# A change to a kernel

A Trainium2 kernel in raw Bass. Each change is traced through the code before it is run; then its result is given, and at the end why.

## The inputs

From the reference program:

~~~python
D_MODEL = 1024
BATCH = 1
SEQ = 512
DEPTH = 1
DEC_BATCH = 8
DEC_SEQ = 4
PAST_LEN = 2048
PAGE_SIZE = 128
HEAD_DIM = 64
N_Q_HEADS = 16
N_KV_HEADS = 2
GQA_GROUP = N_Q_HEADS // N_KV_HEADS
WINDOW = 128
ROPE_THETA = 10000.0
POOL_WIDTH = D_MODEL
POOL_WINDOWS = (2, 4, 8, 16)
N_POOL_GROUPS = len(POOL_WINDOWS)
POOL_GROUP_WIDTH = POOL_WIDTH // N_POOL_GROUPS
POOL_STATE_LEN = max(POOL_WINDOWS) - 1
N_EXPERT_GROUPS = 4
EXPERTS_PER_GROUP = 8
N_EXPERTS = N_EXPERT_GROUPS * EXPERTS_PER_GROUP
TOP_K_INNER = 2
D_EXPERT = 512
MOE_BLOCK = 128
RMS_EPS = 1e-6
Q_W = N_Q_HEADS * HEAD_DIM
KV_W = N_KV_HEADS * HEAD_DIM
OFF_K = Q_W
OFF_V = OFF_K + KV_W
OFF_U = OFF_V + KV_W
OFF_GA = OFF_U + POOL_WIDTH
OFF_GP = OFF_GA + D_MODEL
IN_W = OFF_GP + D_MODEL
kernel_name = 'hybrid_swa_sink_pool_hmoe_step'
_drawn_inputs = setup_inputs
def setup_inputs(seed: int = 0) -> dict:
    key = jax.random.key(seed)
    ks = jax.random.split(key, 24)
    L = DEPTH
    C = POOL_GROUP_WIDTH
    nrm = lambda k, shape, scale: jax.random.normal(k, shape, jnp.float32) * scale
    return {
        'x_prompt': nrm(ks[0], (BATCH, SEQ, D_MODEL), 1.0),
        'x_sample': nrm(ks[1], (DEC_BATCH, DEC_SEQ, D_MODEL), 1.0),
        'cache_k': nrm(ks[2], (L, DEC_BATCH, WINDOW, N_KV_HEADS, HEAD_DIM), 1.0),
        'cache_v': nrm(ks[3], (L, DEC_BATCH, WINDOW, N_KV_HEADS, HEAD_DIM), 1.0),
        'state_pool': nrm(ks[4], (L, DEC_BATCH, POOL_STATE_LEN, POOL_WIDTH), 1.0),
        'norm_mix_g': 1.0 + nrm(ks[5], (L, D_MODEL), 0.05),
        'w_in': nrm(ks[6], (L, D_MODEL, IN_W), D_MODEL ** -0.5),
        'q_norm_g': 1.0 + nrm(ks[7], (L, HEAD_DIM), 0.05),
        'k_norm_g': 1.0 + nrm(ks[8], (L, HEAD_DIM), 0.05),
        'attn_sinks': nrm(ks[9], (L, N_Q_HEADS), 1.0),
        'w_attn_branch': nrm(ks[10], (L, Q_W, D_MODEL), Q_W ** -0.5),
        'pool_mix_w': nrm(ks[11], (L, N_POOL_GROUPS, C, C), C ** -0.5),
        'pool_scale': 1.0 + nrm(ks[12], (L, POOL_WIDTH), 0.1),
        'w_pool_branch': nrm(ks[13], (L, POOL_WIDTH, D_MODEL), POOL_WIDTH ** -0.5),
        'w_out': nrm(ks[14], (L, D_MODEL, D_MODEL), D_MODEL ** -0.5),
        'norm_ffn_g': 1.0 + nrm(ks[15], (L, D_MODEL), 0.05),
        'w_route_group': nrm(ks[16], (L, D_MODEL, N_EXPERT_GROUPS), D_MODEL ** -0.5),
        'b_route_group': nrm(ks[17], (L, N_EXPERT_GROUPS), 0.01),
        'w_route_expert': nrm(ks[18], (L, D_MODEL, N_EXPERTS), D_MODEL ** -0.5),
        'b_route_expert': nrm(ks[19], (L, N_EXPERTS), 0.01),
        'w_expert_gate': nrm(ks[20], (L, N_EXPERTS, D_MODEL, D_EXPERT), D_MODEL ** -0.5),
        'w_expert_up': nrm(ks[21], (L, N_EXPERTS, D_MODEL, D_EXPERT), D_MODEL ** -0.5),
        'w_expert_down': nrm(ks[22], (L, N_EXPERTS, D_EXPERT, D_MODEL), D_EXPERT ** -0.5),
    }
def setup_inputs(seed=0):
    import zlib
    import numpy as np
    out = dict(_drawn_inputs(seed))
    spreads = {}
    factors = {'q_norm_g': 3.873, 'attn_sinks': 4.606, 'b_route_group': 6.363, 'b_route_expert': 5.149}
    for name, (base, spread) in spreads.items():
        noise = np.random.default_rng([zlib.crc32(name.encode()), seed]).standard_normal(out[name].shape)
        drawn = base * np.exp(spread * noise) if base else spread * noise
        out[name] = __import__('jax').numpy.asarray(drawn.astype(out[name].dtype))
    for name, factor in factors.items():
        out[name] = (out[name] * factor).astype(out[name].dtype)
    return out
~~~

## The kernel

This version passes the check below. Parts that the changes do not touch are left out, as marked.

~~~python
from contextlib import ExitStack
import numpy as np
import concourse.bass as bass
from concourse import mybir
ALU = mybir.AluOpType
ACT = mybir.ActivationFunctionType
AX_X = mybir.AxisListType.X
F32 = mybir.dt.float32
BF16 = mybir.dt.bfloat16
U32 = mybir.dt.uint32
I32 = mybir.dt.int32
P = 128
D = 1024
KD = D // P
SEQ = 512
DEC_B, DEC_S = 8, 4
DEC = DEC_B * DEC_S
T = SEQ + DEC
NT = 5
ROWS = [P, P, P, P, DEC]
HALF = T // 2
PAST_LEN = 2048
HD = 64
NKV, NI = 2, 8
# ... lines 25 to 30 left out
NG, EG = 4, 8
NE = NG * EG
DE = 512
JX, JH = D // P, DE // P
C = 64
# ... lines 36 to 42 left out
ORDER = [4, 0, 1, 2, 3]
# ... lines 44 to 46 left out
CONST = {}
# ... lines 48 to 51 left out
    CONST[_name] = (_at, _n)
    _at += _n
NCONST = _at
# ... lines 55 to 95 left out
def build(nc, a, o):
    with ExitStack() as ctx:
        def sb(name, shape, dt=F32):
            return ctx.enter_context(nc.sbuf_tensor(name, shape, dt))
        def sem(name):
            return ctx.enter_context(nc.semaphore(name))
        const = sb("const", [P, NCONST])
        cbf = sb("cbf", [P, 2 * P], BF16)
        g_mix = sb("g_mix", [P, KD])
        g_ffn = sb("g_ffn", [P, 2, KD])
# ... lines 106 to 113 left out
        stat = sb("stat", [P, 3, NT])
# ... lines 115 to 118 left out
        arena = sb("arena", [P, ARENA])
        def split(v, shape):
            if len(shape) == 1:
                return v
            names = "abcd"[:len(shape)]
            return v.rearrange(f"p ({' '.join(names)}) -> p {' '.join(names)}", **dict(zip(names, shape)))
        def area(at, *shape):
            n = int(np.prod(shape))
            assert at + n <= ARENA
            return split(arena[:, at:at + n], shape)
# ... lines 129 to 152 left out
        u_decT = area(47616, KD, DEC)
        x_cols = [area(19584 + t * D, KD, ROWS[t]) for t in range(NT)]
        x_first = [area(27200 + t * D, D) for t in range(NT)]
        rot = area(11968, 4, NT, HD)
        g_qk = area(13248, 2, HD)
        x_sq = area(13376, D)
# ... lines 159 to 164 left out
        kcT = area(7616, DEC_B, P + DEC)
        vc_rows = area(8896, DEC_B, P)
        probs = [area(at, 2048) for at in (11968, 23936)]
        probsT = [area(at, 512) for at in (14016, 14528, 25984, 26496)]
# ... lines 169 to 178 stand in the diff
        dec_x2T = area(49280, KD, DEC)
        CHUNK_AT = [19584 + 4096 * c for c in range(7)] + [0, 4096, 15232]
        EARLY = 7
        x_rows = [area(8192 + s * D, D) for s in range(2)]
        y_rows = [area(10240 + s * D, D) for s in range(2)]
        xT = [area(13568 + s * 512, JX, C) for s in range(2)]
# ... lines 185 to 187 left out
        LIST, LIST_END = 50304, 50688
        part_logits = area(LIST, NT - 1, NG + NE)
        OV = 11264
        one_hot_bf = sb("one_hot_bf", [P, NT, NE], BF16)
# ... lines 192 to 197 left out
        list_i = sb("list_i", [C, NE], U32)
# ... lines 199 to 203 left out
        ps = ctx.enter_context(nc.psum_tensor("ps", [P, 8, 512], F32))
        def cc(name, *shape):
            at, n = CONST[name]
            return split(const[:, at:at + n], shape or (n,))
        ident = cc("ident")
        before_bf, ones_bf = (cbf[:, n * P:(n + 1) * P] for n in range(2))
# ... lines 210 to 275 left out
        out_ready = sem("out_ready")
        x2_ready = sem("x2_ready")
# ... lines 278 to 281 left out
        turned = sem("turned")
# ... lines 283 to 288 left out
        hn_ready = sem("hn_ready")
        logit_ready = sem("logit_ready")
        gexp_ready = sem("gexp_ready")
        choice_ready = sem("choice_ready")
        count_ready = sem("count_ready")
        hit_ready = sem("hit_ready")
        list_ready = sem("list_ready")
# ... lines 296 to 301 stand in the diff
        item_own = sem("item_own")
        xe_ready = sem("xe_ready")
        xe_taken = sem("xe_taken")
# ... lines 305 to 316 left out
        y_start = [sem(f"y_start{t}") for t in range(NT)]
# ... lines 318 to 345 left out
        def blocks(n):
            at = entry_words(entry(n))
# ... lines 348 to 372 left out
        at = [SCRATCH]
        def take(*shape):
            n = int(np.prod(shape))
            at[0] += n
            assert at[0] <= SCRATCH_END
            return area(at[0] - n, *shape)
        logits = take(NG + NE)
        g_tmp, g_pen = take(NG), take(NG)
        allowed, e_tmp = take(NG, EG), take(NG, EG)
        wide = take(2, NE)
# ... lines 383 to 389 stand in the diff
            return half_no(j, 1)
# ... lines 391 to 397 stand in the diff
            return 3 * NE - 1 if e == NE - 1 else 3 * e + 4
        chunk_of = {}
        for e in range(NE):
            chunk_of[up_no(e, 0)], chunk_of[up_no(e, 1)], chunk_of[down_no(e)] = (0, e), (1, e), (2, e)
        def w_up(n):
            return area(CHUNK_AT[n % N_CHUNK], JX // 2, 2, DE)
        def w_down(n):
            return area(CHUNK_AT[n % N_CHUNK], JH, D)
# ... lines 406 to 409 left out
        def _(sp):
# ... lines 411 to 418 left out
            sp.dma_start(const[:, 0:NFIRST], a["const"][:, 0:NFIRST]).then_inc(ident_in, 16)
# ... lines 420 to 427 left out
            sp.dma_start(x_first[3], a["x"][3 * P:SEQ, :]).then_inc(x_in[3], 16)
            for q in range(4):
                sp.dma_start(x_first[4][DEC * q:DEC * (q + 1), :], a["x"][SEQ:, :]).then_inc(x_in[4], 16)
            sp.dma_start(const[:, NFIRST:], a["const"][:, NFIRST:]).then_inc(const_in, 16)
# ... lines 432 to 434 left out
            sp.dma_start(r_bias[:, 0:NG], a["b_group"].partition_broadcast(P)).then_inc(const_in, 16)
            sp.dma_start(r_bias[:, NG:], a["b_expert"].partition_broadcast(P)).then_inc(const_in, 16)
# ... lines 437 to 443 left out
            sp.dma_start(uT[:, :, UP + SEQ:], a["state_T"]).then_inc(state_in, 16)
# ... lines 445 to 462 left out
            for kk in range(2):
                sp.dma_start(w_out[kk], a["w_out"][kk]).then_inc(wo_in, 16)
            sp.dma_start(w_route[:, :, 0:NG], k_major(a["w_group"])).then_inc(route_in, 16)
            sp.dma_start(w_route[:, :, NG:], k_major(a["w_expert"])).then_inc(route_in, 16)
# ... lines 467 to 473 stand in the diff
                if part < 2:
                    sp.dma_start(w_up(n), a["w_gu"][expert_at(e), part]).then_inc(chunk_in[n % N_CHUNK], 16)
                else:
                    sp.dma_start(w_down(n), a["w_ed"][expert_at(e)]).then_inc(chunk_in[n % N_CHUNK], 16)
            def start_y(j):
                t = ORDER[j]
                sp.wait_ge(x2_ready, last_half(j) + 1)
                sp.dma_start(o["y"][t * P:t * P + ROWS[t], :], x[t][0:ROWS[t], :]).then_inc(y_start[t], 16)
            sp.wait_ge(unit_merged, 8)
            for n in range(2):
                load_chunk(n)
# ... lines 485 to 504 stand in the diff
                sp.wait_ge((ga_used, gu_ready, dn_ready)[part], e + 1)
                load_chunk(n)
# ... lines 507 to 520 left out
        def _(pool):
# ... lines 522 to 537 left out
            pool.dma_start(o["ks"][:, WIN - DEC_S:, :], k_rows[0:DEC, 4, :]).then_inc(kv_out, 16)
            pool.dma_start(o["vs"][:, WIN - DEC_S:, :], v_rows[0:DEC, 4, :]).then_inc(kv_out, 16)
# ... lines 540 to 543 left out
            pool.dma_start(o["up_T"], uT[:, :, UP + SEQ - UP:UP + SEQ]).then_inc(nu_out, 16)
            pool.tensor_copy(split(u_decT.rearrange("p k n -> p (k n)"), (KD, DEC_B, DEC_S)),
                             uT[:, :, UP + SEQ:].rearrange("p k (b u) -> p k b u", b=DEC_B)[:, :, :, UP:]).then_inc(u_dec_copied, 1)
            pool.wait_ge(u_dec_copied, 1)
            pool.dma_start(o["us_T"], u_decT).then_inc(nu_out, 16)
            for j, t in enumerate(ORDER[:NT - 1]):
                pool.wait_ge(hn_ready, j + 1)
                pool.dma_start(hn_rows[t * P:t * P + ROWS[t], :], xn[j % 2][0:ROWS[t], :]).then_inc(hn_out[j % 2], 16)
            def gather_x(index, s):
                pool.indirect_dma_start(
                    out=x_rows[s][0:C, :], out_offset=None, in_=hn_rows,
                    in_offset=bass.IndirectOffsetOnAxis(ap=index, axis=0),
                    bounds_check=T - 1, oob_is_err=False).then_inc(x_full[s], 16)
            def add_y(index, s):
                pool.indirect_dma_start(
                    out=o["y"], out_offset=bass.IndirectOffsetOnAxis(ap=index, axis=0),
                    in_=y_rows[s][0:C, :], in_offset=None, compute_op=ALU.add,
                    bounds_check=T - 1, oob_is_err=False).then_inc(y_out[s], 16)
# ... lines 562 to 575 stand in the diff
                if e >= 4:
                    for q in range(2):
                        pool.wait_ge(y_taken[q], e - 3)
                    add_y(list_i[:, e - 4:e - 3], e % 2)
            pool.wait_ge(item_ready, 1)
            n_item = pool.value_load(n_item_i[0:1, 0:1], min_val=0, max_val=NOV)
            with pool.If(n_item > 0):
                pool.wait_ge(y_out[1], 16 * (NE // 2))
                with pool.Fori(0, n_item) as i:
# ... lines 585 to 588 left out
                    gather_x(item_list_i[:, :], 0)
# ... lines 590 to 594 left out
        def _(act):
# ... lines 596 to 598 left out
            def root(t):
                act.wait_ge(x_in[t], 16 if t < NT - 1 else 64)
                act.activation(x_sq, x_first[t], ACT.Square, accum_out=stat[:, 0, t:t + 1]).then_inc(ssq_ready, 1)
# ... lines 602 to 606 left out
            for n in range(3 * NT):
# ... lines 608 to 623 left out
                elif u == 0:
                    act.wait_ge(zeros_set, 4)
                    for v in range(NKV):
                        rows = slice(64 + 32 * v, 96 + 32 * v)
# ... lines 628 to 649 left out
            def take_c12(n):
                m, bank = tiles_of(n)[0], banks(n)[0]
                act.wait_ge(prod_ready, done[(n, "3")])
                if kind(n) == U:
# ... lines 654 to 656 left out
                    copy(split(uT[:, m, UP + SEQ:], (DEC_B, USEG))[:, :, UP:],
                         split(ps[:, bank, SEQ - HALF:HALF], (DEC_B, DEC_S))).then_inc(c12_act, 1)
# ... lines 659 to 690 left out
            def take_heads(i):
                act.wait_ge(o_ready, i + 1)
                if i == DECODE:
                    out = attnT[:, :, SEQ:].rearrange("p i (b s) -> p b i s", s=DEC_S)
                    copy(out, split(ps[:, 5, 0:256], (DEC_B, NI, DEC_S))).then_inc(o_taken, 1)
                    return
                b, g = group(i)[0:2]
                copy(attnT[:, 4 * g:4 * g + 4, b * P:(b + 1) * P], split(ps[:, 5, :], (4, P))).then_inc(o_taken, 1)
# ... lines 699 to 769 left out
            def square(j, c):
                t = ORDER[j]
                r, cols = ROWS[t], slice(0, D) if j == 0 else slice(c * 512, (c + 1) * 512)
                act.wait_ge(x2_ready, half_no(j, c) + 1)
# ... lines 774 to 776 left out
            def root2(j):
# ... lines 778 to 782 left out
                act.activation(stat[0:r, 1, t:t + 1], ssq[0:r, 0 if j == 0 else 1, t:t + 1], ACT.Sqrt,
                               bias=eps[0:r, :] if j == 0 else half_ms[0:r, t:t + 1], scale=1.0 / D).then_inc(root2_ready, 1)
            def take_turned(h):
                act.wait_ge(turned, h + 1)
                above(act, logit_ready, h - 1)
                if h == 0:
                    copy(dec_x2T, split(ps[:, 4, 0:KD * DEC], (KD, DEC))).then_inc(x2T_taken, 1)
                    return
                copy(x2T[(h - 1) % 2], split(ps[:, 4, :], (4, P))).then_inc(x2T_taken, 1)
            def normalised(j):
# ... lines 793 to 795 left out
                act.activation(xn[j % 2][0:r, :], x[t][0:r, :], ACT.Copy, scale=stat[0:r, 2, t:t + 1]).then_inc(hn_ready, 1)
# ... lines 797 to 803 left out
            for j in range(1, NT):
                square(j, 1)
                root2(j)
                if j < NT - 1:
                    take_turned(half_no(j, 1))
                normalised(j)
            act.wait_ge(choice_ready, NT)
            act.activation(g_exp, g_diff, ACT.Exp)
            act.activation(e_exp, e_diff, ACT.Exp).then_inc(gexp_ready, 1)
            def take_hidT(e, s):
                act.wait_ge(hidT_ready, e + 1)
                copy(hidT[s], split(ps[:, 4 + s, 0:JH * C], (JH, C))).then_inc(hidT_taken, 1)
# ... lines 816 to 823 left out
            def step(e, k, half):
                s = k % 2
                take_hidT(e - 1, 1 - s)
                do_silu(e, s)
# ... lines 828 to 833 stand in the diff
            with act.Fori(1, STEPS) as it:
                for k in range(1, 1 + UNROLL):
                    step(it * UNROLL + k, k, it * (UNROLL // 2) + k // 2)
# ... lines 837 to 847 left out
        def _(dve):
# ... lines 849 to 853 left out
            def over(v, n):
                return v.unsqueeze(2).to_broadcast((v.shape[0], v.shape[1], n))
            def across(v, n):
                return v.unsqueeze(1).to_broadcast((v.shape[0], n, v.shape[1]))
            tt, ts, stt = dve.tensor_tensor, dve.tensor_scalar, dve.scalar_tensor_tensor
            dve.wait_ge(g_in, 16)
            def gained(t):
                r, at = ROWS[t], t * P
                dve.wait_ge(xT_in[t], 16)
                tt(hU[:, :, at:at + r], x_cols[t], over(g_mix[:], r), ALU.mult).then_inc(hT_ready, 1)
            def inverse(t):
                dve.wait_ge(root_ready, t + 1)
                dve.reciprocal(stat[:, 2, t:t + 1], stat[:, 1, t:t + 1]).then_inc(rstd_ready, 1)
# ... lines 867 to 890 left out
                dve.tensor_copy(before_bf, cc("before"))
# ... lines 892 to 896 left out
            def scale_hT(t):
                r, at = ROWS[t], t * P
                dve.wait_ge(rb_ready, 1)
                rb = ps[:, 2 + t // 4, (t % 4) * P:(t % 4) * P + r]
                tt(hT[:, :, at:at + r], hU[:, :, at:at + r], across(rb, KD), ALU.mult).then_inc(hT_scaled, 1)
# ... lines 902 to 907 left out
            def last_sums(b, at):
                dve.wait_ge(tsum_ready, at + 2)
                tt(b["t2"], b["22"], b["t1"], ALU.subtract).then_inc(tsum_ready, 1)
                dve.wait_ge(tsum_ready, at + 3)
                tt(b["t4"], b["21"], b["t2"], ALU.subtract).then_inc(tsum_ready, 1)
            def take_rotT(n):
                u, t = n // NT, tile_of[n]
                r, at = ROWS[t], t * P
# ... lines 916 to 997 left out
            def gated(n, m, h, value):
                cols = slice(h * HALF, (h + 1) * HALF)
# ... lines 1000 to 1005 left out
            def take_c22(n):
# ... lines 1007 to 1010 left out
                if kind(n) == U:
# ... lines 1012 to 1014 left out
                    tt(split(uT[:, m, UP + SEQ:], (DEC_B, USEG))[:, :, UP:], split(xx[:, SEQ - HALF:], (DEC_B, DEC_S)),
                       split(y[:, SEQ - HALF:], (DEC_B, DEC_S)), ALU.add).then_inc(c22_taken, 1)
# ... lines 1017 to 1073 left out
            def maxima(i, v):
                dve.wait_ge(s_ready, i + 1)
                if i == DECODE:
                    link(dve.memset(d_probs[:, :, 160:256], 0.0))
                    tt(d_probs[:, :, 0:160], ps[:, 0:4, 0:160], cc("dec_mask", 4, 160), ALU.add).then_inc(s_taken, 1)
# ... lines 1079 to 1081 left out
                    ts(d_stat[:, 2, :], d_stat[:, 0, :], dec_sink[:, 0:1], None, ALU.add).then_inc(nmax_ready, 1)
                    return
                s, (b, g, w, tiles) = i % 2, group(i)
                p, cols = probs[s][:, 4 * v * w:4 * (v + 1) * w], slice(4 * v, 4 * v + 4)
                tt(split(p, (2, 2, w)), ps[:, 2 * v:2 * v + 2, 0:2 * w].rearrange("p b (i k) -> p b i k", i=2),
                   cc("band")[:, 2 * P - w:].unsqueeze(1).unsqueeze(1).to_broadcast((P, 2, 2, w)), ALU.add).then_inc(s_taken, 1)
# ... lines 1088 to 1090 left out
                tt(a_stat[:, s, 2, cols], a_stat[:, s, 0, cols], neg_sink[:, g, v, :], ALU.subtract).then_inc(nmax_ready, 1)
            def normalise(i, v):
                dve.wait_ge(exp_ready, first_half[i] + v + 1)
                if i == DECODE:
# ... lines 1095 to 1097 left out
                    tt(d_probs[:, :, 0:160], d_probs[:, :, 0:160], over(d_stat[:, 1, :], 160), ALU.mult).then_inc(p_ready, 1)
                    return
                s, w, cols = i % 2, group(i)[2], slice(4 * v, 4 * v + 4)
                link(tt(a_stat[:, s, 1, cols], a_stat[:, s, 1, cols], a_stat[:, s, 3, cols], ALU.add))
                dve.reciprocal(a_stat[:, s, 1, cols], a_stat[:, s, 1, cols]).then_inc(inv_ready, 1)
# ... lines 1103 to 1113 left out
            dve.tensor_copy(kcT[:, :, P:], kT[:, SEQ:].unsqueeze(1).to_broadcast((P, DEC_B, DEC))).then_inc(own_keys, 1)
# ... lines 1115 to 1158 left out
            def add_out(j, c):
                t = ORDER[j]
                r, h = ROWS[t], half_no(j, c)
                dve.wait_ge(x_again[t], 16)
# ... lines 1163 to 1169 stand in the diff
                ins.then_inc(x2_ready, 1)
            def half_mean(j):
                t = ORDER[j]
                r = ROWS[t]
                dve.wait_ge(ssq2_ready, half_no(j, 0) + 1)
                ts(half_ms[0:r, t:t + 1], ssq[0:r, 0, t:t + 1], 1.0 / D, EPS, ALU.mult, ALU.add).then_inc(half_ms_ready, 1)
            def inverse2(j):
                t = ORDER[j]
                r = ROWS[t]
                dve.wait_ge(root2_ready, j + 1)
                dve.reciprocal(stat[0:r, 2, t:t + 1], stat[0:r, 1, t:t + 1]).then_inc(rstd2_ready, 1)
            def choice(j):
                t = ORDER[j]
                r = ROWS[t]
                lg, g_t, pen, allow, e_t = (v[0:r] for v in (logits, g_tmp, g_pen, allowed, e_tmp))
                gm, gb, m1, b1, m2, b2 = (v[0:r, :] for v in (g_max, g_best, e_max1, e_best1, e_max2, e_best2))
                gl, el = lg[:, 0:NG], split(lg[:, NG:], (NG, EG))
                g_rank, e_rank = cc("group_rank")[0:r, :], split(cc("expert_rank")[0:r, :], (NG, EG))
                hots = [pick[0:r, c, t, 1, :].rearrange("p (e g) -> p g e", g=NG) for c in range(2)]
# ... lines 1189 to 1191 left out
                if j > 0:
                    base = part_logits[0:r, t, :]
                    link(stt(base, base, stat[0:r, 2, t:t + 1], r_bias[0:r, :], ALU.mult, ALU.add))
                dve.wait_ge(logit_ready, last_half(j) + 1)
                stt(lg, ps[0:r, 6, t * 36:(t + 1) * 36], stat[0:r, 2, t:t + 1], base, ALU.mult, ALU.add)\
# ... lines 1197 to 1199 left out
                link(stt(g_t, gl, gm, g_rank, ALU.is_equal, ALU.mult))
                link(dve.tensor_reduce(gb, g_t, AX_X, ALU.max))
                link(ts(pen, g_t, gb, NEVER, ALU.not_equal, ALU.mult))
                link(tt(allow, el, over(pen, EG), ALU.add))
                link(dve.tensor_reduce(m1, flat_allow, AX_X, ALU.max))
                link(stt(e_t, allow, m1, e_rank, ALU.is_equal, ALU.mult))
                link(dve.tensor_reduce(b1, flat_e, AX_X, ALU.max))
                link(ts(hots[0], e_t, b1, None, ALU.is_equal))
                link(stt(allow, hots[0], NEVER, allow, ALU.mult, ALU.add))
                link(dve.tensor_reduce(m2, flat_allow, AX_X, ALU.max))
                link(stt(e_t, allow, m2, e_rank, ALU.is_equal, ALU.mult))
                link(dve.tensor_reduce(b2, flat_e, AX_X, ALU.max))
                link(ts(hots[1], e_t, b2, None, ALU.is_equal))
                ts(g_diff[0:r, t, :], gl, gm, None, ALU.subtract)
# ... lines 1214 to 1229 stand in the diff
            link(dve.memset(e_diff, 0.0))
            add_out(0, 0)
            inverse2(0)
# ... lines 1233 to 1239 left out
            for j in range(1, NT):
                add_out(j, 1)
                if j == 1:
                    dve.wait_ge(logit_ready, NT)
                    dve.tensor_copy(part_logits, split(ps[:, 6, 36 * NT:36 * (2 * NT - 1)], (NT - 1, NG + NE))).then_inc(first_logits, 1)
                    dve.wait_ge(first_logits, 1)
                if j == NT - 1:
                    dve.wait_ge(turned, last_half(j) + 1)
                    dve.tensor_copy(x2T[1], split(ps[:, 4, :], (4, P))).then_inc(x2T_last, 1)
                inverse2(j)
                if j > 1:
# ... lines 1251 to 1256 stand in the diff
            link(dve.tensor_reduce(g_share, g_exp, AX_X, ALU.add))
            link(dve.reciprocal(g_share, g_share))
            link(ts(w_second, e_exp, 1.0, None, ALU.add))
            link(dve.reciprocal(w_second, w_second))
            link(tt(w_first, g_share, w_second, ALU.mult))
            link(tt(w_second, w_first, e_exp, ALU.mult))
            for c, w in enumerate((w_first, w_second)):
                ins = tt(pick[:, c, :, 1, :], pick[:, c, :, 1, :], over(w, NE), ALU.mult)
            ins.then_inc(hit_ready, 1)
            dve.wait_ge(list_ready, 2)
            link(dve.tensor_copy(list_w[:], ps[0:C, 4, 0:NE]))
            dve.wait_ge(count_ready, 1)
            link(dve.tensor_copy(count[:], ps[:, 7, 256:256 + NE]))
            def exclusive_sum(out, v, cum):
                link(dve.memset(cum[0][:, 0:NE], 0.0))
                link(dve.memset(cum[1][:, 0:NE], 0.0))
                link(dve.tensor_copy(cum[0][:, NE:], v))
                n, s = 1, 0
                while n < NE:
# ... lines 1276 to 1284 stand in the diff
                    .then_inc(hid_ready, 1)
            def take_y(e, s, turn):
                dve.wait_ge(dn_ready, e + 1)
# ... lines 1288 to 1290 left out
            def column(table, e):
                return table[0:C, e:e + 1] if isinstance(e, int) else table[0:C, bass.ds(e, 1)]
            def step(e, k, half, last=False):
                s = k % 2
                hidden(e, s, column(list_w, e))
                if not last:
                    take_x(e + 1, 1 - s)
                if not isinstance(e, int) or e > 0:
                    take_y(e - 1, 1 - s, half - (1 - s))
            def list_items():
                at = [LIST]
                def take(*shape):
                    n = int(np.prod(shape))
                    at[0] += n
                    return area(at[0] - n, *shape)
                more, before, base = (take(NE) for _ in range(3))
                cums = [take(2 * NE) for _ in range(2)]
                steps, total = take(NOV), take(1)
                assert at[0] <= LIST_END
                for t in range(2, NT):
                    dve.wait_ge(y_start[t], 16)
                edges_at = CONST["cos"][0]
                edges = split(const[:, edges_at:edges_at + NE * 8], (NE, 8))
                sel, tmp = (area(OV + c * NOV * NE, NOV, NE) for c in range(2))
                link(tt(edges, over(count[:], 8), across(cc("chunk_edge"), NE), ALU.is_gt))
                link(dve.tensor_reduce(more, edges, AX_X, ALU.add))
                exclusive_sum(before, more, cums)
                link(ts(base, before, -float(C), float(C), ALU.mult, ALU.add))
                link(tt(sel, over(cc("item"), NE), across(before, NOV), ALU.is_ge))
                link(tt(before, before, more, ALU.add))
                link(tt(tmp, over(cc("item"), NE), across(before, NOV), ALU.is_lt))
                link(tt(sel, sel, tmp, ALU.mult))
                for c, v in enumerate((cc("expert_id"), base)):
                    link(tt(tmp, sel, across(v, NOV), ALU.mult))
                    link(dve.tensor_reduce(item[:, c, :], tmp, AX_X, ALU.add))
                link(ts(steps, cc("item"), float(C), None, ALU.mult))
                link(tt(item[:, 1, :], item[:, 1, :], steps, ALU.add))
# ... lines 1328 to 1334 stand in the diff
                step(k, k, k // 2)
            with dve.Fori(1, STEPS) as it:
                for k in range(1, 1 + UNROLL):
# ... lines 1338 to 1340 left out
            def list_item(i):
# ... lines 1342 to 1344 left out
                for c in range(2):
                    ts(item_rank[:, c, :], rank[:, c, :], chunk, None, ALU.subtract).then_inc(item_own, 1)
                    dve.wait_ge(item_own, i * N_ITEM + (c * 2 + 1))
                    tt(hit[:, c], across(cc("place"), NT), over(item_rank[:, c, :], C), ALU.is_equal).then_inc(item_own, 1)
                dve.wait_ge(item_own, i * N_ITEM + 4)
                dve.sem_inc(hit_ready, 1)
                dve.wait_ge(list_ready, i + 3)
                for c, out in enumerate((item_list_i, item_list_w)):
                    stt(item_tmp[:], cc("expert_id")[0:C, :], item[0:C, 0, bass.ds(i, 1)],
                        ps[0:C, 0, c * NE:(c + 1) * NE], ALU.is_equal, ALU.mult).then_inc(item_own, 1)
# ... lines 1355 to 1357 left out
                    ts(out[:], item_row[:], float(NOBODY) if c == 0 else 0.0, None, ALU.add).then_inc(item_own, 1)
# ... lines 1359 to 1370 left out
        def _(pe):
            mm, transpose = pe.matmul, pe.transpose
            def rotT(n):
# ... lines 1374 to 1379 left out
                if u == 0:
                    transpose(ps[:, n % 2, 0:r], k_rows[0:r, t, :], ident[0:r, 0:r]).then_inc(rotT_ready, 1)
# ... lines 1382 to 1423 left out
            def product(n, q):
# ... lines 1425 to 1462 left out
                for k in range(4):
                    ins = mm(out, w[:, k, :], tokens[:, k, :], start=k == 0 and q in "127", stop=k == 3,
                             skip_group_check=q not in "127")
# ... lines 1466 to 1480 left out
            def scores(i):
# ... lines 1482 to 1484 left out
                if i == DECODE:
                    pe.wait_ge(cache_in, 32)
                    pe.wait_ge(own_keys, 1)
                    for v in range(NKV):
                        rows = slice(64 * v, 64 * v + 64)
# ... lines 1490 to 1497 left out
                for j in range(4):
                    for v in range(NKV):
                        rows = slice(64 * v, 64 * v + 64)
# ... lines 1501 to 1503 left out
            def probsT_turn(k):
# ... lines 1505 to 1510 left out
                for j in range(4):
                    if i == DECODE:
                        rows = d_probs[:, 2 * kb + j // 2, (j % 2) * P:(j % 2 + 1) * P]
                    else:
                        rows = split(probs[i % 2][:, 0:8 * w], (NKV, 4, w))[:, v, j, kb * P:(kb + 1) * P]
                    ins = transpose(ps[:, 4 - 4 * (k % 2), j * P:(j + 1) * P], rows, ident)
                ins.then_inc(pT_ready, 1)
            def mixed_values(i):
                above(pe, o_taken, i)
                if i == DECODE:
                    for g in range(4):
# ... lines 1522 to 1524 left out
                        for v in range(NKV):
                            rows = slice(64 * v, 64 * v + 64)
                            mm(split(ps[rows, 5, 64 * g:64 * g + 64], (2, 32)), v_rows[:, 4, rows],
                               split(fresh, (2, 64))[:, :, 32 * v:32 * v + 32], start=True, stop=False)
                            for bb in range(2):
                                b, at = 2 * g + bb, 32 * (2 * bb + v)
# ... lines 1531 to 1535 left out
                for kb in range(len(tiles)):
                    for v in range(NKV):
                        k, rows = first_turn[i] + v * len(tiles) + kb, slice(64 * v, 64 * v + 64)
# ... lines 1539 to 1587 left out
            product(N_UNIT - 1, "4")
            def dec_out():
                for k in range(KD):
# ... lines 1591 to 1597 stand in the diff
                j, c = half_of(h)
                t = ORDER[j]
                if ks[0] == 0:
                    above(pe, x2_ready, h - 3)
                for k in ks:
                    ins = mm(ps[:, out_bank(h), :], merged[:, k, t * P:(t + 1) * P], w_out[c][:, k, :],
                             start=k == 0, stop=k == KD - 1)
                if ks[-1] == KD - 1:
                    ins.then_inc(out_ready, 1)
            def turn(h):
                pe.wait_ge(x2_ready, h + 1)
                above(pe, x2T_taken, h)
                if h == 0:
                    for k in range(KD):
                        ins = transpose(ps[:, 4, k * DEC:(k + 1) * DEC], x[NT - 1][0:DEC, k * P:(k + 1) * P], ident[0:DEC, 0:DEC])
                else:
                    j, c = half_of(h)
                    t = ORDER[j]
                    for k in range(4):
                        ins = transpose(ps[:, 4, k * P:(k + 1) * P], x[t][:, (4 * c + k) * P:(4 * c + k + 1) * P], ident)
                ins.then_inc(turned, 1)
            def route(h):
# ... lines 1620 to 1630 left out
                at = 36 * t if c == 1 else 36 * (NT + t)
                ks = range(KD) if h == 0 else range(4 * c, 4 * c + 4)
                for k in ks:
                    rows = dec_x2T[:, k, :] if h == 0 else x2T[(h - 1) % 2][:, k % 4, :]
# ... lines 1635 to 1637 left out
            def tile_ranks(j):
                t = ORDER[j]
                above(pe, hit_ready, j)
                for i in range(j):
                    mm(ps[0:ROWS[t], 7, t * NE:(t + 1) * NE], ones_bf[0:ROWS[ORDER[i]], 0:ROWS[t]],
                       one_hot_bf[0:ROWS[ORDER[i]], ORDER[i], :], start=i == 0, stop=False)
                pe.wait_ge(choice_ready, j + 1)
                mm(ps[0:ROWS[t], 7, t * NE:(t + 1) * NE], before_bf[0:ROWS[t], 0:ROWS[t]], one_hot_bf[0:ROWS[t], t, :],
                   start=j == 0, stop=True).then_inc(rank_ready, 1)
            def tile_list(j):
                t = ORDER[j]
                r = ROWS[t]
                pe.wait_ge(hit_ready, j + 1)
                for c in range(2):
                    ins = mm(ps[0:C, 5, 0:NE], hit[0:r, c, t, :], pick[0:r, c, t, 0, :], start=j == 0 and c == 0,
                             stop=j == NT - 1 and c == 1)
                if j == NT - 1:
                    ins.then_inc(list_ready, 1)
# ... lines 1656 to 1661 stand in the diff
                half_out(h, (2, 3))
                if h > NT + 1:
                    tile_ranks(h - NT - 1)
                route(h - 1)
# ... lines 1666 to 1683 stand in the diff
                        r = ROWS[t]
# ... lines 1685 to 1692 stand in the diff
            def turn_x(e, s, full):
                before_transposing(x_full[s], full)
                rows = x_rows[s][0:C, :].rearrange("c (p j) -> c j p", j=JX)
                for j in range(JX):
                    ins = transpose(ps[:, s, j * C:(j + 1) * C], rows[:, j, :], ident[0:C, 0:C])
                ins.then_inc(xe_ready, 1)
            def gate_up(e, s, n, more):
                pe.wait_ge(xe_taken, e + 1)
                for h, used in enumerate((ga_used, gu_ready)):
                    pe.wait_ge(chunk_in[(n + h) % N_CHUNK], chunk_landed(n + h) + more)
                    w = w_up(n + h)
                    for jj in range(JX // 2):
                        j = h * (JX // 2) + jj
# ... lines 1706 to 1711 stand in the diff
                for j in range(JH):
                    ins = transpose(ps[:, 4 + s, j * C:(j + 1) * C], rows[:, j, :], ident[0:C, 0:C])
                ins.then_inc(hidT_ready, 1)
            def down(e, s, n, more):
                pe.wait_ge(hidT_taken, e + 1)
                pe.wait_ge(chunk_in[n % N_CHUNK], chunk_landed(n) + more)
                for q in range(2):
                    above(pe, y_taken[q], e - 1)
                for j in range(JH):
                    for q in range(2):
                        ins = mm(ps[64 * q:64 * q + C, 6 + s, :], hidT[s][:, j, :], w_down(n)[:, j, 512 * q:512 * q + 512],
                                 start=j == 0, stop=j == JH - 1)
# ... lines 1724 to 1737 stand in the diff
            with pe.Fori(1, STEPS) as it:
                for k in range(1, 1 + UNROLL):
                    step(it * UNROLL + k, k, it * (UNROLL // 2) + k // 2, it * (16 * 3 * UNROLL // N_CHUNK))
            e = NE - 1
            step(e, e, e // 2, 0, last=True)
            turn_hid(e, 1)
            down(e, 1, down_no(e), 0)
            filled = -(-3 * NE // N_CHUNK)
            pe.wait_ge(item_ready, 1)
            n_item = pe.value_load(n_item_i[0:1, 0:1], min_val=0, max_val=NOV)
            with pe.If(n_item > 0):
# ... lines 1749 to 1755 stand in the diff
def kernel(x_prompt, x_sample, cache_k, cache_v, state_pool, norm_mix_g, w_in, q_norm_g, k_norm_g, attn_sinks,
           w_attn_branch, pool_mix_w, pool_scale, w_pool_branch, w_out, norm_ffn_g, w_route_group,
           b_route_group, w_route_expert, b_route_expert, w_expert_gate, w_expert_up, w_expert_down):
# ... lines 1759 to 1762 left out
    by_column = [w_cols[:, :, U_OFF:GA_OFF], w_cols[:, :, GA_OFF:GP_OFF], w_cols[:, :, GP_OFF:],
                 f(w_pool_branch)[0].reshape(KD, P, D).transpose(1, 0, 2),
                 f(w_attn_branch)[0].reshape(NKV, NI, HD, D).transpose(0, 2, 1, 3).reshape(P, KD, D)]
    arrays = {
        "x": np.concatenate([f(x_prompt).reshape(SEQ, D), f(x_sample).reshape(DEC, D)]),
        "cache_k": f(cache_k).reshape(DEC_B, WIN, P), "cache_v": f(cache_v).reshape(DEC_B, WIN, P),
        "cache_kT": f(cache_k).reshape(DEC_B, WIN, P).transpose(2, 0, 1),
        "state": f(state_pool).reshape(DEC_B, PAST_U, D),
# ... lines 1771 to 1773 left out
        "xd_T": f(x_sample).reshape(DEC, KD, P).transpose(2, 1, 0),
# ... lines 1775 to 1809 left out
~~~

## The check

Each version is built for the chip and then run in the instruction-level simulator with its race detector on. The run must end, and the outputs must be finite and agree with the reference within bounds. A version can fail by a data race, a semaphore race, a deadlock, NaN or inf, wrong values, a read of memory that it has not written, or a refusal by the build. The simulator fills memory that was never written with NaN and refuses most reads of bytes that still belong to an earlier tile.

## Change 1, to the kernel above

~~~diff
--- before.py
+++ after.py
@@ -169,10 +169,12 @@
         d_probs = area(11968, 4, 256)
         w_out = [area(4096 * c, KD, 512) for c in range(2)]
         x_at = [area(8192 + s * D, D) for s in range(4)]
-        x = [x_at[0], x_at[1], x_at[2], x_at[3], x_at[3]]
+        x = x_at + [const[:, CONST["cos"][0]:CONST["cos"][0] + D]]
+        pick_at = [const[:, CONST["before"][0] + t * C:CONST["before"][0] + (t + 1) * C] for t in range(NT)]
+        zero_row = area(50304 + (NT - 1) * (NG + NE), P)
         pick = area(12288, 2, NT, 2, NE)
         hit = area(12928, 2, NT, C)
-        xn = [area(at, D) for at in (13568, 48256)]
+        xn = [area(at, D) for at in (48256, 13568)]
         w_route = area(14592, KD, NG + NE)
         SCRATCH, SCRATCH_END = 14880, 15232
         x2T = [area(49280 + 512 * c, 4, P) for c in range(2)]
@@ -296,6 +298,9 @@
         rows_listed = sem("rows_listed")
         hn_out = [sem(f"hn_out{s}") for s in range(2)]
         hn_last = sem("hn_last")
+        zero_row_set = sem("zero_row_set")
+        pick_scaled = sem("pick_scaled")
+        picked = sem("picked")
         item_ready = sem("item_ready")
         chunk_in = [sem(f"chunk_in{s}") for s in range(N_CHUNK)]
         x_full = [sem(f"x_full{s}") for s in range(2)]
@@ -383,7 +388,7 @@
         g_max, g_best, e_max1, e_best1, e_max2, e_best2 = (take(1) for _ in range(6))
         g_diff, g_exp = take(NT, NG), take(NT, NG)
         e_diff, e_exp = take(NT), take(NT)
-        g_share, w_first, w_second = (take(NT) for _ in range(3))
+        g_share, w_first, w_second, first_scale = (take(NT) for _ in range(4))
         def half_no(j, c):
             return 0 if j == 0 else (NT - 1) * c + j
         def last_half(j):
@@ -391,7 +396,7 @@
         def half_of(h):
             return ((h - 1) % (NT - 1) + 1, (h - 1) // (NT - 1)) if h else (0, 1)
         def out_bank(h):
-            return h % 4
+            return (h - 1) % 4 if h else 3
         def up_no(e, h):
             return h if e == 0 else 3 * e - 1 + h
         def down_no(e):
@@ -467,7 +472,7 @@
             sp.dma_start(g_ffn[:], a["g_ffn"]).then_inc(gffn_in, 16)
             def load_x(t):
                 sp.dma_start(x[t][0:ROWS[t], :], a["x"][t * P:t * P + ROWS[t], :]).then_inc(x_again[t], 16)
-            for t in ORDER[:4]:
+            for t in ORDER:
                 load_x(t)
             def load_chunk(n):
                 part, e = chunk_of[n]
@@ -485,20 +490,16 @@
             start_y(0)
             for n in range(2, EARLY):
                 load_chunk(n)
-            sp.wait_ge(y_start[ORDER[0]], 16)
-            sp.wait_ge(turned, 1)
-            sp.wait_ge(hn_ready, 1)
-            load_x(ORDER[4])
+            sp.wait_ge(out_ready, half_no(NT - 1, 0) + 1)
+            load_chunk(EARLY)
             for j in range(1, NT - 1):
                 start_y(j)
-            sp.wait_ge(out_ready, half_no(NT - 1, 0) + 1)
-            load_chunk(EARLY)
-            start_y(NT - 1)
+            sp.wait_ge(out_ready, half_no(NT - 1, 1) + 1)
+            load_chunk(EARLY + 1)
             sp.wait_ge(hn_ready, NT)
             t = ORDER[NT - 1]
             sp.dma_start(hn_rows[t * P:t * P + ROWS[t], :], xn[(NT - 1) % 2][0:ROWS[t], :]).then_inc(hn_last, 16)
-            load_chunk(EARLY + 1)
-            sp.wait_ge(x_full[0], 16)
+            start_y(NT - 1)
             load_chunk(EARLY + 2)
             for n in range(N_CHUNK, 3 * NE):
                 part, e = chunk_of[n - N_CHUNK]
@@ -562,14 +563,15 @@
             pool.wait_ge(hn_out[0], 32)
             pool.wait_ge(hn_out[1], 32)
             pool.wait_ge(hn_last, 16)
-            for t in range(2):
+            for t in range(3):
                 pool.wait_ge(y_start[t], 16)
+            pool.wait_ge(xe_ready, 1)
             pool.wait_ge(rows_listed, 1)
-            for e in range(2):
-                gather_x(list_i[:, e:e + 1], e)
-            for t in range(2, NT):
+            gather_x(list_i[:, 1:2], 1)
+            gather_x(list_i[:, 2:3], 0)
+            for t in range(3, NT):
                 pool.wait_ge(y_start[t], 16)
-            for e in range(2, NE + 4):
+            for e in range(3, NE + 4):
                 if e < NE:
                     pool.wait_ge(xe_ready, e - 1)
                     gather_x(list_i[:, e:e + 1], e % 2)
@@ -828,6 +830,7 @@
                 take_y(e - 1, 1 - s, half - (1 - s))
             for t in range(2, NT):
                 act.wait_ge(y_start[t], 16)
+            act.wait_ge(hn_last, 16)
             do_silu(0, 0)
             for k in range(1, 1 + UNROLL):
                 step(k, k, k // 2)
@@ -1163,7 +1166,7 @@
                 dve.wait_ge(out_ready, h + 1)
                 if j == 0:
                     for q, cols in enumerate(slice(at, at + D // 4) for at in range(0, D, D // 4)):
-                        ins = tt(x[t][0:r, cols], ps[DEC * q:DEC * (q + 1), 0, 0:D // 4], x[t][0:r, cols], ALU.add)
+                        ins = tt(x[t][0:r, cols], ps[DEC * q:DEC * (q + 1), out_bank(0), 0:D // 4], x[t][0:r, cols], ALU.add)
                 else:
                     cols = slice(c * 512, (c + 1) * 512)
                     ins = tt(x[t][0:r, cols], ps[0:r, out_bank(h), :], x[t][0:r, cols], ALU.add)
@@ -1214,16 +1217,26 @@
                 tt(e_diff[0:r, t:t + 1], m2, m1, ALU.subtract)
                 tt(one_hot_bf[0:r, t, :], pick[0:r, 0, t, 1, :], pick[0:r, 1, t, 1, :], ALU.add).then_inc(choice_ready, 1)
                 ts(pick[0:r, :, t, 0, :], pick[0:r, :, t, 1, :], cc("token")[0:r, t:t + 1], None, ALU.mult)
+                dve.wait_ge(choice_ready, j + 1)
+                ts(first_scale[0:r, t:t + 1], one_hot_bf[0:r, t, 0:1], stat[0:r, 2, t:t + 1], None, ALU.mult)\
+                    .then_inc(pick_scaled, 1)
             def hits(j):
                 t = ORDER[j]
                 r = ROWS[t]
                 dve.wait_ge(rank_ready, j + 1)
+                dve.wait_ge(pick_scaled, j + 1)
+                ts(pick_at[t][0:r, :], cc("place")[0:r, :], ps[0:r, 7, t * NE:t * NE + 1], first_scale[0:r, t:t + 1],
+                   ALU.is_equal, ALU.mult).then_inc(picked, 1)
                 link(tt(wide[0:r], pick[0:r, :, t, 1, :], across(ps[0:r, 7, t * NE:(t + 1) * NE], 2), ALU.mult))
                 link(dve.tensor_reduce(rank[0:r, :, t], wide[0:r], AX_X, ALU.add))
                 tt(hit[0:r, :, t, :], across(cc("place")[0:r, :], 2), over(rank[0:r, :, t], C), ALU.is_equal).then_inc(hit_ready, 1)
+            def take_x(e, s):
+                dve.wait_ge(xe_ready, e + 1)
+                tt(xT[s], split(ps[:, s, :], (JX, C)), over(g_ffn[:, 1, :], C), ALU.mult).then_inc(xe_taken, 1)
             dve.wait_ge(gffn_in, 16)
             dve.wait_ge(route_in, 32)
             tt(w_route, w_route, over(g_ffn[:, 0, :], NG + NE), ALU.mult).then_inc(route_scaled, 1)
+            dve.memset(zero_row[0:1, :], 0.0).then_inc(zero_row_set, 1)
             dve.memset(rank[:], 0.0)
             dve.memset(pick[:, :, NT - 1], 0.0)
             dve.memset(g_diff, 0.0)
@@ -1251,6 +1264,8 @@
                     hits(j - 1)
                 choice(j)
             hits(NT - 1)
+            dve.wait_ge(hn_out[1], 32)
+            take_x(0, 0)
             dve.wait_ge(list_ready, 1)
             ts(list_i[:], ps[0:C, 5, 0:NE], float(NOBODY), None, ALU.add).then_inc(rows_listed, 1)
             dve.wait_ge(gexp_ready, 1)
@@ -1276,9 +1291,6 @@
                     link(tt(cum[1 - s][:, NE:], cum[s][:, NE:], cum[s][:, NE - n:2 * NE - n], ALU.add))
                     n, s = 2 * n, 1 - s
                 link(tt(out, cum[s][:, NE:], v, ALU.subtract))
-            def take_x(e, s):
-                dve.wait_ge(xe_ready, e + 1)
-                tt(xT[s], split(ps[:, s, :], (JX, C)), over(g_ffn[:, 1, :], C), ALU.mult).then_inc(xe_taken, 1)
             def hidden(e, s, weight):
                 dve.wait_ge(silu_ready, e + 1)
                 stt(hid[s][0:C, :], ps[0:C, 2 + s, :], weight, silu[s][0:C, :], ALU.mult, ALU.mult)\
@@ -1328,7 +1340,6 @@
                 link(dve.tensor_copy(item_i[:], item[:, 0, :]))
                 link(dve.tensor_reduce(total, more, AX_X, ALU.add))
                 dve.tensor_copy(n_item_i[:], total).then_inc(item_ready, 1)
-            take_x(0, 0)
             step(0, 0, 0)
             list_items()
             for k in range(1, 1 + UNROLL):
@@ -1591,7 +1602,7 @@
                     if k == KD - 2:
                         pe.wait_ge(unit_merged, 8)
                     for q in range(4):
-                        ins = mm(ps[DEC * q:DEC * (q + 1), 0, 0:D // 4], merged[:, k, SEQ:], w_out[q // 2][:, k, q % 2 * 256:(q % 2 + 1) * 256],
+                        ins = mm(ps[DEC * q:DEC * (q + 1), out_bank(0), 0:D // 4], merged[:, k, SEQ:], w_out[q // 2][:, k, q % 2 * 256:(q % 2 + 1) * 256],
                                  start=k == 0, stop=k == KD - 1)
                 ins.then_inc(out_ready, 1)
             def half_out(h, ks):
@@ -1656,6 +1667,20 @@
             pe.wait_ge(wo_in, 32)
             pe.wait_ge(unit_merged, 7)
             dec_out()
+            def clear_rows():
+                pe.wait_ge(zero_row_set, 1)
+                pe.wait_ge(x2_ready, half_no(1, 1) + 1)
+                for q in range(4):
+                    mm(ps[:, 0, q * P:(q + 1) * P], zero_row[0:1, :], ident[0:1, :], start=True, stop=True)
+            def pick_rows(j, *js):
+                t = ORDER[j]
+                r = ROWS[t]
+                pe.wait_ge(picked, j + 1)
+                rows = x[t][0:r, :].rearrange("c (p j) -> c j p", j=JX)
+                for jj in js:
+                    ins = mm(ps[:, 0, jj * C:(jj + 1) * C], rows[:, jj, :], pick_at[t][0:r, :], start=False, stop=True,
+                             skip_group_check=True)
+                return ins
             for h in range(1, 2 * NT - 1):
                 half_out(h, (0, 1))
                 turn(h - 1)
@@ -1666,18 +1691,25 @@
                 half_out(h, (4, 5, 6, 7))
                 if h == 3:
                     tile_ranks(0)
-                if h in (5, 7, 8):
-                    tile_list({5: 0, 7: 1, 8: 2}[h])
+                if h == 5:
+                    tile_list(0)
+                if h == 7:
+                    tile_list(1)
+                    clear_rows()
+                    pick_rows(0, 0, 1, 2, 3)
+            pick_rows(0, 4, 5, 6, 7)
             turn(2 * NT - 2)
             tile_ranks(NT - 2)
+            pick_rows(1, 0, 1, 2)
             route(2 * NT - 2)
+            pick_rows(1, 3, 4, 5, 6, 7)
+            tile_list(2)
+            pick_rows(2, *range(JX))
             tile_list(NT - 2)
+            pick_rows(3, *range(JX))
             tile_ranks(NT - 1)
+            pick_rows(NT - 1, *range(JX)).then_inc(xe_ready, 1)
             tile_list(NT - 1)
-            for t in range(NT):
-                r = ROWS[t]
-                ins = mm(ps[:, 7, 256:256 + NE], ones_bf[0:r, :], one_hot_bf[0:r, t, :], start=t == 0, stop=t == NT - 1)
-            ins.then_inc(count_ready, 1)
             def list_rows(out, first, n):
                 for c in range(2):
                     for t in range(NT):
@@ -1685,8 +1717,13 @@
                         ins = mm(out, hit[0:r, c, t, :], pick[0:r, c, t, first:first + n, :],
                                  start=c == 0 and t == 0, stop=c == 1 and t == NT - 1)
                 ins.then_inc(list_ready, 1)
-            pe.wait_ge(hit_ready, NT + 1)
-            list_rows(ps[0:C, 4, 0:NE], 1, 1)
+            def list_weights():
+                for t in range(NT):
+                    r = ROWS[t]
+                    ins = mm(ps[:, 7, 256:256 + NE], ones_bf[0:r, :], one_hot_bf[0:r, t, :], start=t == 0, stop=t == NT - 1)
+                ins.then_inc(count_ready, 1)
+                pe.wait_ge(hit_ready, NT + 1)
+                list_rows(ps[0:C, 4, 0:NE], 1, 1)
             def before_transposing(sem, value):
                 pe.wait_ge(sem, value)
                 pe.sem_inc(passed_pe, 1)
@@ -1706,6 +1743,8 @@
                         mm(ps[0:C, 2 + s, :], xT[s][:, j, :], w[:, jj, 0, :], start=j == 0, stop=j == JX - 1)
                         ins = mm(ps[64:64 + C, 2 + s, :], xT[s][:, j, :], w[:, jj, 1, :], start=j == 0, stop=j == JX - 1)
                     ins.then_inc(used, 1)
+                    if h == 0 and isinstance(e, int) and e == 0:
+                        list_weights()
             def turn_hid(e, s):
                 before_transposing(hid_ready, e + 1)
                 rows = hid[s][0:C, :].rearrange("c (p j) -> c j p", j=JH)
@@ -1724,14 +1763,15 @@
                 ins.then_inc(dn_ready, 1)
             def step(e, k, half, more, last=False):
                 s = k % 2
+                if isinstance(e, int) and e == 0:
+                    gate_up(0, 0, up_no(0, 0), 0)
+                    turn_x(1, 1, 16)
+                    return
                 if not last:
-                    turn_x(e + 1, 1 - s, (half + 1 + s) * 16)
-                if not isinstance(e, int) or e > 0:
-                    turn_hid(e - 1, 1 - s)
+                    turn_x(e + 1, 1 - s, (half + 1) * 16)
+                turn_hid(e - 1, 1 - s)
                 gate_up(e, s, up_no(k, 0), more)
-                if not isinstance(e, int) or e > 0:
-                    down(e - 1, 1 - s, down_no(k - 1), more)
-            turn_x(0, 0, 16)
+                down(e - 1, 1 - s, down_no(k - 1), more)
             step(0, 0, 0, 0)
             for k in range(1, 1 + UNROLL):
                 step(k, k, k // 2, 0)
@@ -1749,7 +1789,7 @@
                 with pe.Fori(0, n_item) as i:
                     pe.wait_ge(hit_ready, i + (NT + 2))
                     list_rows(ps[0:C, 0, 0:2 * NE], 0, 2)
-                    turn_x(i + NE, 0, i * 16 + 16 * (NE // 2 + 1))
+                    turn_x(i + NE, 0, i * 16 + 16 * (NE // 2))
                     gate_up(i + NE, 0, 0, i * 16 + 16 * filled)
                     turn_hid(i + NE, 0)
                     down(i + NE, 0, 2, i * 16 + 16 * filled)
~~~

### Trace

1. The hunks in order.
   - Views: tile 4 of `x` moves to `const[cos : cos+1024]`. `pick_at` is five 64-column slices from `before`. `zero_row` is at 50448. The two `xn` slots swap.
   - Semaphores `zero_row_set`, `pick_scaled` and `picked` are added.
   - Scratch gains `first_scale`. `out_bank` becomes `(h - 1) % 4`, with 3 for h=0.
   - SP: all five `load_x` up front; chunks 7, 8, 9 and the `start_y` calls reordered; the `x_full[0]` wait removed.
   - Pool: no gather for expert 0. Expert 1 goes to slot 1 and expert 2 to slot 0, after `xe_ready` 1.
   - ACT: `hn_last` wait before `do_silu(0, 0)`.
   - DVE: `add_out` bank, `first_scale`, `pick_at`, early `take_x(0, 0)`, zero row.
   - PE: `clear_rows` and `pick_rows` into bank 0, list weights moved inside `gate_up(0)`, new step 0, new `x_full` counts.

2. Spaces. Scratch: 36 + 8 + 64 + 64 + 6 + 40 + 10 + 20 = 248 words of 352. `zero_row` is 50448..50576, after `part_logits` (50304..50448) and below `LIST_END` 50688. `list_items` reuses those words only after DVE has passed `take_x(0, 0)`, which waits for `xe_ready` 1, behind the zero matmuls. Closed.

3. Does `x[4]` in `const` destroy a live constant? It covers 1024 columns from `cos` on 32 partitions, and `pick_at` covers 320 from `before`. The table order is in lines left out, so neither range can be checked against `place`, `token`, `item` or the ranks. `before` itself is copied to `before_bf` beforehand. `load_x` formerly wrote 11264..12288 at this same point, over `probs[0]` from 11968, so its unseen wait had to follow attention. Later, `edges` overwrites the first 256 columns after `y_start[4]` and `xe_ready` 1, so both the store and the PE reads are over. The table order stays a residual risk.

4. The `xn` swap. j = 0, 2, 4 use 48256..49280; j = 1, 3 use 13568..14592. `xT[0]` is 13568..14080. `take_x(0, 0)` first does `dve.wait_ge(hn_out[1], 32)`, and slot 1 has exactly two DMAs (j=1, j=3), so 32 means both landed. The last tile (j=4) leaves from 48256 under `hn_last`. ACT waits for that before its first silu write, and DVE's `hid` follows `silu_ready`. Closed.

5. Bank order of the output halves. h=0 uses bank 3; h=1..8 use 0,1,2,3,0,1,2,3. Reuse distance: h=4 on bank 3 follows h=0, and `above(pe, x2_ready, 1)` covers it; h=5 on bank 0 needs `x2_ready` 2, which covers h=1. `dec_out` starts at `unit_merged` 7 and writes bank 3 instead of 0. Does the eighth unit still use bank 3? The `banks` function is left out, so this is not decided by printed lines; it is the second residual risk.

6. Bank 0 for the picked rows. `clear_rows` runs at h=7 and waits for `x2_ready` `half_no(1, 1) + 1` = 6, so DVE has read h=5 out of bank 0. h=6, 7, 8 use banks 1, 2, 3. No other engine touches bank 0 until `take_x`, gated by `xe_ready`. Closed for collisions.

7. Written bits. Each of the four zero matmuls has start=True. By the Trainium skill's PSUM page each clears the bits of the whole bank, so after q=3 only columns 384..511 have bits set. Does that lose anything? `pick_rows(0, 0..3)` writes columns 0..255 with bits clear: overwrite, set. `pick_rows(0, 4..7)` overwrites 256..383 and adds onto zero in 384..511. M is 128, so all quadrants are covered alike. Later tiles find set bits and add. All the `pick_rows` matmuls in bank 0 have start=False, and starts in banks 4, 5 and 7 do not clear bank 0. Correct sums.

8. What the pick computes. `pick_at[row, c]` is (place == rank of column 0) times one_hot[row, 0] times rstd. The matmul gives x[row] times rstd in column c, in the same `"c (p j) -> c j p"` layout as the gathered rows. `xn` is also x times `stat[:, 2]`, and `g_ffn` is applied in `take_x`. Empty slots become zero and have weight zero. Both operands are fp32. Values agree.

9. Operands of the new DVE ops. `ts` takes the PSUM column as one pointer scalar and `first_scale` as the other, both fp32, so of the same dtype as the Trainium skill's Vector page demands of two pointer scalars; the output is SBUF and the tensor input is one. `one_hot_bf` is read after `choice_ready` j+1, and `first_scale` after `pick_scaled` j+1, so same-engine read-after-write is waited for. Only r rows are written and only r rows read by PE, 32 for tile 4. Closed.

10. Bank 7 reads. Tile ranks j waits for `hit_ready` j, and the new PSUM read precedes that tile's hit write in DVE's FIFO, with rank arithmetic between. The count matmul now comes after `xe_taken` 1, which follows `hits(NT-1)`. Closed.

11. Deadlock walk. h=7: `tile_ranks(1)` precedes `tile_list(1)`, which needs `hits(1)`; DVE reaches it at j=2, with out h=6 done. Then x2_ready 6 is already met, and `picked` 1 is set in `hits(0)`, before `hit_ready` 1 that PE met at h=5. Tail: `turn(8)` needs x2_ready 9; DVE gets there after choice(3), fed by route(7) at h=8. `pick_rows(1)` needs `picked` 2, already passed. `route(8)` precedes `pick_rows(3)` and choice(4); `hits(3)` needs `tile_ranks(3)`, issued earlier. `pick_rows(4)` needs `hits(4)`, fed by `tile_ranks(4)` just before. DVE's `take_x` waits for `xe_ready`, which needs nothing later from DVE. No cycle.

12. `list_weights` inside `gate_up(0)`. It waits for `hit_ready` 6, set after ACT's exps, which need `choice_ready` 5 only. DVE is past `take_x`, which needs `xe_ready` 1 from `pick_rows(4)`, and `rows_listed`, which needs list_ready 1 from `tile_list(4)`, both issued before. Bank 2's accumulation is interrupted but banks 7 and 4 are separate zero regions. `turn_hid(0, 0)` reuses bank 4 after `hid_ready`, past the `list_w` copy. Closed.

13. Gather counts. `x_full[1]`: experts 1,3,..,31; `x_full[0]`: 2,4,..,30. k=1: `turn_x(2, 0, 16)`; k=2: `turn_x(3, 1, 32)`; k=3: `turn_x(4, 0, 32)`; e=30: `turn_x(31, 1, 256)`, 16 gathers. Overflow item 0 waits for 256 = 15 even gathers plus its own. All match. Pool's first loop trip e=3 waits for `xe_ready` 2, after `turn_x(1)`. First gathers overwrite x[1] and x[0] after `y_start` 0..2 and `xe_ready` 1. Closed.

14. `passed_pe` rises one time fewer, because `turn_x(0)` is gone. No printed line waits on it. Left open.

15. SP. Chunk 7 lands on `w_out[0]` after `out_ready` 5; chunk 8 on `w_out[1]` after `out_ready` 9; chunk 9 at 15232..19328 later still, where any `merged` read has ended by `out_ready` 9. The removed `x_full[0]` wait guarded nothing printed. `start_y(4)` follows hn_last's issue, and ACT, DVE and Pool wait for `y_start[3]` before touching `y_rows[1]`, `OV` or adding. No cycle.

16. Weighing. No fault follows from printed lines. The riskiest new access is the start=False accumulation in bank 0, closed by `pe.wait_ge(x2_ready, half_no(1, 1) + 1)` and the bit trace in step 7. What remains is hidden: the constant table's order, the last unit's banks, and `passed_pe`. If one fails, wrong values or a race on bank 3 would be met first. The forecast is a pass.

Verdict before the run: it passes the check (chance of passing: 77 in 100).

### Result

The version passed the check. It also gave the right result on a Trainium2 chip.

## Why change 1 passed

A near version failed with a data race:

~~~text
RaceCondition: Single-core race (core 0)
WRITE(arena) without proper synchronization with prior op READ(arena) that updates hn_last to 16, but this WRITE only waited on hn_last >= 0. The prior op is SDMA packets on HWDGE queue of SP (qSPDynamicHW) engines 0,1,2,3,4,5,6,7,8,9,10,11,12,13,14,15 (#74 on engine 0).
Prior Instruction I-158 :  SP DMACopy wait:S[hn_ready]>=5 out=[dt.float32@hn_rows_set+393216:[[1024, 128], [1, 1024]]] in=[dt.float32@arena_set+13568:[[50688, 128], [1, 1024]]] queue=qSPDynamicHW mode=Copy oob_is_err=True cce_op=AluOpType.bypass single_packet=False ant_dge_precooked=True  update:S[hn_last]+=16
[cut]
~~~

From that version to this one:

~~~diff
--- before.py
+++ after.py
@@ -175,5 +175,5 @@
         pick = area(12288, 2, NT, 2, NE)
         hit = area(12928, 2, NT, C)
-        xn = [area(at, D) for at in (13568, 48256)]
+        xn = [area(at, D) for at in (48256, 13568)]
         w_route = area(14592, KD, NG + NE)
         SCRATCH, SCRATCH_END = 14880, 15232
@@ -831,4 +831,5 @@
             for t in range(2, NT):
                 act.wait_ge(y_start[t], 16)
+            act.wait_ge(hn_last, 16)
             do_silu(0, 0)
             for k in range(1, 1 + UNROLL):
@@ -1264,4 +1265,5 @@
                 choice(j)
             hits(NT - 1)
+            dve.wait_ge(hn_out[1], 32)
             take_x(0, 0)
             dve.wait_ge(list_ready, 1)
~~~

The change removes the ordering that used to protect `xT[0]`. Before it, `take_x(0, 0)` waited for `xe_ready`, which followed `turn_x(0, 0, 16)` and a gather issued after `pool.wait_ge(hn_last, 16)`. Now `xe_ready` 1 comes from `pick_rows`, which has no link to that store.

In the near version the last normalised tile (j=4) sat in `xn[0]` at 13568. The message names that DMA: it reads `arena_set+13568` under `hn_ready` >= 5 and updates `hn_last`. The later WRITE had waited only on `hn_last >= 0`. The cut message does not name it; likely it is `take_x(0, 0)` writing `xT[0]`, 13568 to 14080.

Here `xn = [area(at, D) for at in (48256, 13568)]` puts the last tile at 48256. Slot 13568 holds only j=1 and j=3. Both leave on `hn_out[1]`, so `dve.wait_ge(hn_out[1], 32)` waits for both to complete.

`act.wait_ge(hn_last, 16)` likely guards the other slot against ACT's first silu write; that buffer's address is not printed. The rule is from the message and the DMA page: an issued DMA still reads its source, and only the full semaphore count shows that it has finished.

The trace in hindsight. The forecast was right. Step 4 decided it: it recomputed both slots, counted two DMAs on `hn_out[1]` and noted the `hn_last` wait on ACT. The counts hold on recount: 248 scratch words of 352, `x2_ready` 6, `x_full` 16, 32, 32 and 256, and bits left only in columns 384 to 511. Steps 3, 5 and 14 left open the constant table's order, the last unit's banks and `passed_pe`; the simulator pass and the right chip result settle them for these inputs. Step 15 guessed about `merged`, whose address is not printed; the run found no race there.

To carry over. When a change produces a value by a new path and drops the old gather, list every store whose completion that gather had waited for. For each, find a full-count wait before the first write over the store's source buffer.
